# A change to a kernel

A Trainium2 kernel in Tile for eight cores. Each change is traced through the code before it is run; then its result is given, and at the end why.

## The inputs

From the reference program:

~~~python
D_MODEL = 1024
BATCH = 1
SEQ = 1024
DEPTH = 1
CTX_LEN = 256
GRID_W = 64
MIX_WIDTH = D_MODEL
POOL_WIDTH = MIX_WIDTH // 2
POOL_GROUPS = 4
POOL_GROUP_W = POOL_WIDTH // POOL_GROUPS
POOL_WINDOWS = (2, 4, 8, 16)
GLA_WIDTH = MIX_WIDTH - POOL_WIDTH
GLA_HEADS = 4
GLA_DV = GLA_WIDTH // GLA_HEADS
GLA_DK = GLA_DV // 2
GLA_QK = GLA_HEADS * GLA_DK
GATE_RANK = 16
GATE_NORM = 16.0
CHUNK = 32
N_EXPERTS = 16
N_GROUPS = 4
EXPERTS_PER_GROUP = N_EXPERTS // N_GROUPS
TOP_K = 2
D_EXPERT = D_MODEL // 2
MOE_BLOCK = 128
N_MOD = 6
EPS = 1e-6
IN_SPLITS = (POOL_WIDTH, POOL_WIDTH + GLA_QK, POOL_WIDTH + 2 * GLA_QK,
             POOL_WIDTH + 2 * GLA_QK + GLA_WIDTH, POOL_WIDTH + 2 * GLA_QK + 2 * GLA_WIDTH)
IN_WIDTH = IN_SPLITS[-1] + 2 * GATE_RANK
kernel_name = "hybrid_pool_gla_moe_prefix_dit"
_drawn_inputs = setup_float32
def setup_float32(seed: int = 0) -> dict:
    key = jax.random.key(0)
    ks = jax.random.split(key, 22)
    nrm = lambda kk, shape, scale: scale * jax.random.normal(kk, shape, jnp.float32)
    return {
        "x": nrm(ks[0], (BATCH, SEQ, D_MODEL), 1.0),
        "c": nrm(ks[1], (BATCH, D_MODEL), 1.0),
        "ctx": nrm(ks[2], (BATCH, CTX_LEN, D_MODEL), 1.0),
        "c_ctx": nrm(ks[3], (D_MODEL,), 1.0),
        "w_mod": nrm(ks[4], (DEPTH, D_MODEL, N_MOD * D_MODEL), 0.5 * D_MODEL ** -0.5),
        "b_mod": nrm(ks[5], (DEPTH, N_MOD * D_MODEL), 0.02),
        "norm1": 1.0 + nrm(ks[6], (DEPTH, D_MODEL), 0.05),
        "norm2": 1.0 + nrm(ks[7], (DEPTH, D_MODEL), 0.05),
        "w_in": nrm(ks[8], (DEPTH, D_MODEL, IN_WIDTH), D_MODEL ** -0.5),
        "w_gk2": nrm(ks[9], (DEPTH, 2, GATE_RANK, GLA_QK), GATE_RANK ** -0.5),
        "b_gk": nrm(ks[10], (DEPTH, 2, GLA_QK), 0.5),
        "w_pool": nrm(ks[11], (DEPTH, POOL_GROUPS, POOL_GROUP_W, POOL_GROUP_W), POOL_GROUP_W ** -0.5),
        "pool_scale": 1.0 + nrm(ks[12], (DEPTH, POOL_WIDTH), 0.1),
        "gla_gain": 1.0 + nrm(ks[13], (DEPTH, GLA_DV), 0.05),
        "w_out": nrm(ks[14], (DEPTH, MIX_WIDTH, D_MODEL), MIX_WIDTH ** -0.5),
        "w_router": nrm(ks[15], (D_MODEL, N_EXPERTS), D_MODEL ** -0.5),
        "router_bias": nrm(ks[16], (N_EXPERTS,), 0.01),
        "w1": nrm(ks[17], (DEPTH, N_EXPERTS, D_MODEL, D_EXPERT), D_MODEL ** -0.5),
        "w3": nrm(ks[18], (DEPTH, N_EXPERTS, D_MODEL, D_EXPERT), D_MODEL ** -0.5),
        "w2": nrm(ks[19], (DEPTH, N_EXPERTS, D_EXPERT, D_MODEL), D_EXPERT ** -0.5),
        "norm_f": 1.0 + nrm(ks[20], (D_MODEL,), 0.05),
    }
def setup_float32(seed=0):
    import zlib
    import numpy as np
    out = dict(_drawn_inputs(seed))
    spreads = {}
    factors = {'ctx': 4.025, 'c_ctx': 4.714, 'gla_gain': 3.256}
    for name, (base, spread) in spreads.items():
        noise = np.random.default_rng([zlib.crc32(name.encode()), seed]).standard_normal(out[name].shape)
        drawn = base * np.exp(spread * noise) if base else spread * noise
        out[name] = __import__('jax').numpy.asarray(drawn.astype(out[name].dtype))
    for name, factor in factors.items():
        out[name] = (out[name] * factor).astype(out[name].dtype)
    return out
def setup_inputs():
    return {k: jnp.asarray(v).astype(jnp.bfloat16) for k, v in setup_float32(0).items()}
~~~

## The kernel

This version passes the check below. Parts that the changes do not touch are left out, as marked.

~~~python
import numpy as np
import ml_dtypes
from concourse import mybir, bass
from concourse.libnrt import PhysicalAddress, get_dma_mask_from_physical, logical_to_physical_core_id
ALL = ("core_a", "core_b", "hbm")
GRP = [list(range(8))]
BF = mybir.dt.bfloat16
F32 = mybir.dt.float32
I32 = mybir.dt.int32
ENG = (mybir.EngineType.PE, mybir.EngineType.Activation, mybir.EngineType.DVE, mybir.EngineType.Pool, mybir.EngineType.SP)
OP = mybir.AluOpType
AF = mybir.ActivationFunctionType
AX = mybir.AxisListType
CAP = 40
GROUPS = ((0, 16), (16, 16), (32, 8))
NJ = len(GROUPS)
WINDOWS = (2, 4, 8, 16)
BIG = 1e30
# ... lines 19 to 32 left out
def _tables():
# ... lines 34 to 36 left out
    ident = np.eye(128)
    kt = np.zeros((128, 2, 4, 128))
    qt = np.zeros((128, 2, 128))
    for d in range(2):
        cum = (s <= i) if d == 0 else (s >= i)
        for c in range(4):
            ref = (t <= 32 * c + 15) if d == 0 else (t >= 32 * c + 16)
            kk = ref[:, None].astype(float) - cum
            valid = (t < 32 * (c + 1)) if d == 0 else (t >= 32 * c)
            kt[:, d, c, :] = kk * valid[None, :]
            cols = slice(32 * c, 32 * c + 32)
            qt[:, d, cols] = cum[:, cols].astype(float) - ref[:, None]
    kst = np.stack([(s > i), (s < i)], 1).astype(float)
    mask = np.stack([(s <= i), (s >= i)], 1).astype(float)
    iota = np.tile(1.0 + np.arange(CAP)[None, :], (128, 1)).astype(float)
    early = np.concatenate([ident, np.ones((128, 128))], 1)
    late = np.concatenate([
        kst.reshape(128, -1), kt.reshape(128, -1), qt.reshape(128, -1), mask.reshape(128, -1), iota], 1)
    rows = np.zeros((8, 128, 4, 8, 2))
    cols = np.zeros((128, 5, 128))
    p = np.arange(128)
    for g, w in enumerate(WINDOWS):
        rm, cm = _box(16, w), _box(64, w)
        for a in range(8):
            for j in range(8):
                for q in range(2):
                    rows[a, :, g, j, q] = rm[2 * j + p // 64, 2 * a + q]
# ... lines 64 to 66 left out
    return early.astype(bf), late.astype(bf), rows.reshape(8, 128, -1).astype(bf), cols.reshape(128, -1).astype(bf)
def kernel(tc, ins, outs):
    nc = tc.nc
    V, A, T, G, S = nc.vector, nc.scalar, nc.tensor, nc.gpsimd, nc.sync
# ... lines 71 to 74 left out
    rows_d = nc.inline_tensor(rows_np, name="rows_tab")
    cols_d = nc.inline_tensor(cols_np, name="cols_tab")
    def bc(ap, shape):
        return ap.to_broadcast(shape)
    def after(load, inst):
# ... lines 80 to 86 stand in the diff
            return ps.tile(shape, dt, tag="b", name=name)
        def warmup(n):
            w = bank([128, 256], name="wb")
            for _ in range(n):
                T.matmul(w[:], ident, early[:], start=True, stop=True)
        def sload(dst, src, eng=None):
            return (eng or S).dma_start(out=dst, in_=src)
        m1g = rx.tile([128, 8, 32], F32, name="m1g")
        m2g = rx.tile([128, 8, 32], F32, name="m2g")
# ... lines 96 to 102 stand in the diff
        def preload(func, src=None):
            A.activation(warm[:, 1:2], warm[:, 0:1] if src is None else src, func)
        preload(AF.Tanh)
        cp = sb.tile([2, 128], BF, name="cp")
        sload(cp[0:1, :], ins["c"][:, :])
        sload(cp[1:2, :], ins["c_ctx"][:].rearrange("(o p) -> o p", o=1), A)
        wm1 = sb.tile([128, 2048], BF, tag="wm1", name="wm1")
        sload(wm1[:], ins["w_mod"][0, :, 0:2048])
        early = sb.tile([128, 256], BF, name="early")
        sload(early[:], early_d[:, :], A)
        xt = sb.tile([128, 1024], BF, name="xt")
        sload(xt[:], ins["x"][0, :, :])
        ct = sb.tile([32, 1024], BF, name="ct")
        sload(ct[:], ins["ctx"][0, :, :], A)
        ident = early[:, 0:128]
        ones = early[:, 128:256]
        vp = sb.tile([69, 128], BF, name="vp")
        sload(vp[0:48, :], ins["b_mod"][0, :].rearrange("(a p) -> a p", p=128), G)
        sload(vp[48:56, :], ins["norm1"][0, :].rearrange("(a p) -> a p", p=128), G)
        winQK = sb.tile([128, 8, 512], BF, tag="W0", name="winQK")
        def load_win(lo, hi, tag, nm):
            t = winQK[:, :, lo - 512:hi - 512] if tag == "W0" else sb.tile([128, 8, hi - lo], BF, tag=tag, name="win" + nm)
            return t, sload(t[:], ins["w_in"][0, :, lo:hi].rearrange("(k p) f -> p k f", p=128))
        sload(vp[56:64, :], ins["norm2"][0, :].rearrange("(a p) -> a p", p=128))
        sload(vp[64:68, :], ins["pool_scale"][0, :].rearrange("(a p) -> a p", p=128))
        sload(vp[68:69, :], ins["gla_gain"][:, :])
        winR, _ = load_win(2048, 2080, "WR", "R")
        w2g = sb.tile([33, 512], BF, name="w2g")
        V.memset(w2g[:], 0.0)
        sload(w2g[0:16, 0:256], ins["w_gk2"][0, 0, :, :])
        sload(w2g[16:32, 256:512], ins["w_gk2"][0, 1, :, :])
        sload(w2g[32:33, :], ins["b_gk"][:, :, :].rearrange("o n k -> o (n k)"), G)
# ... lines 135 to 140 left out
        IOTA = late[:, 1792:1792 + CAP]
# ... lines 142 to 145 left out
        ss = sb.tile([128, 1], F32, name="ss")
        ssc = sb.tile([32, 1], F32, name="ssc")
        rT = sb.tile([33, 160], BF, name="rT")
        V.memset(rT[32:33, :], 1.0)
        mone = sb.tile([128, 1], F32, name="mone")
# ... lines 151 to 159 stand in the diff
        colt = sb.tile([128, 5, 128], BF, name="colt")
        wpool = sb.tile([128, 4, 128], BF, name="wpool")
        wr = sb.tile([128, 8, 16], BF, name="wr")
        rbias = sb.tile([128, 16], BF, name="rbias")
        wouth = [sb.tile([128, 4, 1024], BF, tag=f"og{i}", name=f"wout{i}") for i in range(2)]
        normfb = sb.tile([128, 1024], BF, name="normfb")
        pid = S.partition_id()
        gates["m1"] = sload(rowt[:], rows_d[bass.ds(pid, 1), :, :].rearrange("o p f -> (o p) f"))
        winK, _ = load_win(768, 1024, "W0", "K")
        winV, _ = load_win(1024, 1536, "W1", "V")
        sload(late[:, 0:256], late_d[:, 0:256])
        sload(colt[:], cols_d[:, :].rearrange("p (g f) -> p g f", g=5))
        winU, _ = load_win(0, 512, "W2", "U")
        sload(late[:, 256:], late_d[:, 256:])
        winQ, _ = load_win(512, 768, "W0", "Q")
        sload(rbias[:], ins["router_bias"][:].rearrange("(o e) -> o e", o=1).to_broadcast([128, 16]))
        sload(wpool[:], ins["w_pool"][0, :, :, :].rearrange("g c d -> c g d"))
        sload(wr[:], ins["w_router"][:, :].rearrange("(k p) f -> p k f", p=128))
        winG, gates["kv"] = load_win(1536, 2048, "W3", "G")
        gates["sn"] = sload(wm2[:], ins["w_mod"][0, :, 2048:6144])
        for half in range(2):
            for q in range(2):
# ... lines 182 to 189 stand in the diff
                r = free.pop(0)
                inc = cc.remote_dma_broadcast_einops(dst, src_, remote_sem=r, **{mode: pat})
                cc.wait_inc(r, inc, acquire=[dst])
            th0 = wk.tile([2, 128], F32, name="th0")
            A.activation(th0[:], cp[:], AF.Tanh, scale=0.5)
            preload(AF.Softplus, th0[0:1, 0:1])
            cs = wk.tile([2, 128], F32, name="cs")
            V.scalar_tensor_tensor(cs[:], th0[:], 1.0, cp[:], OP.add, OP.mult)
            csb = wk.tile([2, 128], BF, name="csb")
            V.tensor_scalar(csb[:], cs[:], 0.5, None, OP.mult)
            pc = bank([128, 2], F32)
            T.matmul(pc[:], csb[:], ident[0:2, 0:2], start=True, stop=True)
# ... lines 202 to 208 left out
            after(gates["m1"], cTi)
            gather(m1g[:], m1[:], "R p f -> S p R f", "repeat")
            def rstd_of(ss, n, width, nm):
                p = ss.shape[0]
                m = wk.tile([p, width], F32, name=nm + "_m")
                V.tensor_scalar(m[:], ss, 1.0 / n, 1e-6, OP.mult, OP.add)
                r = sb.tile([p, width], F32, name=nm)
                G.tensor_tensor(r[:], m[:], mhalf[0:p, 0:width], OP.pow)
                return r
            junk = wk.tile([128, 1024], BF, tag="junk", name="junk")
            A.activation(junk[:], xt[:], AF.Square, accum_out=ss[:, 0:1])
            rsx = rstd_of(ss[:, 0:1], 1024.0, 1, "rsx")
            junk2 = wk.tile([32, 1024], BF, tag="junk2", name="junk2")
            A.activation(junk2[:], ct[:], AF.Square, accum_out=ssc[:])
            rsc = rstd_of(ssc[:], 1024.0, 1, "rsc")
            xn = sb.tile([128, 1024], BF, tag="xn", name="xn")
            V.tensor_scalar(xn[:], xt[:], rsx[:, 0:1], None, OP.mult)
            pv = bank([128, 69], F32)
            T.matmul(pv[:], vp[:], ident[0:69, 0:69], start=True, stop=True)
# ... lines 228 to 232 left out
            cn = sb.tile([32, 1024], BF, tag="cn", name="cn")
            V.tensor_scalar(cn[:], ct[:], rsc[0:32, 0:1], None, OP.mult)
            warmup(10)
            px = [bank([128, 4, 128], BF, name=f"px{i}") for i in range(2)]
            pcx = bank([128, 8, 32], BF, name="pcx")
            for k in range(8):
                T.transpose(px[k % 2][:, k // 2, 0:128], xn[:, k * 128:(k + 1) * 128], ident)
            for k in range(8):
                T.transpose(pcx[:, k, :], cn[:, k * 128:(k + 1) * 128], ident[0:32, 0:32])
            pxr = bank([128, 8, 128], BF)
            for k in range(8):
                T.transpose(pxr[:, k, :], xt[:, k * 128:(k + 1) * 128], ident)
            warmup(4)
            m1r = wk.tile([128, 16, 2], F32, name="m1r")
            V.tensor_reduce(m1r[:].rearrange("p a b -> p (a b)"), m1g[:].rearrange("p r f -> p f r"), AX.X, OP.add)
            mA = sb.tile([128, 8, 2], F32, name="mA")
            mB = sb.tile([128, 8, 2], F32, name="mB")
            b1 = bc(bm[:, 0:16].rearrange("p (a o) -> p a o", o=1), [128, 16, 2])
            n1p = wk.tile([128, 8, 2], F32, name="n1p")
            V.scalar_tensor_tensor(n1p[:], b1[:, 8:16, :], 1.0, bc(n1T.rearrange("p (a o) -> p a o", o=1), [128, 8, 2]), OP.add, OP.mult)
            V.tensor_tensor(mA[:], m1r[:, 8:16, :], bc(n1T.rearrange("p (a o) -> p a o", o=1), [128, 8, 2]), OP.mult)
            V.tensor_tensor(mA[:], mA[:], n1p[:], OP.add)
            V.tensor_tensor(mB[:], m1r[:, 0:8, :], b1[:, 0:8, :], OP.add)
            hcf = wk.tile([128, 8, 32], F32, tag="junk2", name="hcf")
            V.tensor_tensor(hcf[:], pcx[:], bc(mA[:, :, 1:2], [128, 8, 32]), OP.mult)
            hc_ = sb.tile([128, 8, 32], BF, name="hc_")
            G.tensor_tensor(hc_[:], hcf[:], bc(mB[:, :, 1:2], [128, 8, 32]), OP.add)
            hx = []
            for k in range(8):
                h = sb.tile([128, 128], BF, name=f"hx{k}")
                pk_ = px[k % 2][:, k // 2, 0:128]
                if k % 2 == 0:
                    V.tensor_scalar(h[:], pk_, mA[:, k, 0:1], mB[:, k, 0:1], OP.mult, OP.add)
                else:
                    A.activation(h[:], pk_, AF.Identity, bias=mB[:, k, 0:1], scale=mA[:, k, 0:1])
                hx.append(h)
            xT = sb.tile([128, 8, 128], BF, name="xT")
            pr = bank([32, 160])
            for k in range(8):
                T.matmul(pr[:, 0:128], winR[:, k, :], hx[k][:], start=(k == 0), stop=(k == 7), skip_group_check=True)
            for k in range(8):
                T.matmul(pr[:, 128:160], winR[:, k, :], hc_[:, k, :], start=False, stop=(k == 7), skip_group_check=True)
# ... lines 275 to 277 left out
            V.tensor_scalar(negi[:], ident, -1.0, None, OP.mult)
# ... lines 279 to 297 left out
            def rows_of(g):
                G.tensor_tensor(rowm[:, g * 16:g * 16 + 16, :], bc(colt[:, 4:5, 0:64], [128, 16, 64]),
                                bc(rowt[:, g * 16:g * 16 + 16].rearrange("p (a o) -> p a o", o=1), [128, 16, 64]), OP.mult)
# ... lines 301 to 305 left out
            for x_, (sp, n) in enumerate(((spx, 128), (spc, 32))):
                for d in range(2):
                    T.matmul(pe[x_][:, d, :], KST[0:n, d, 0:n], sp[:, d * 256:(d + 1) * 256], start=True, stop=True)
            ptot = bank([128, 2, 4])
            for x_, (sp, n) in enumerate(((spx, 128), (spc, 32))):
                for c4 in range(4):
                    T.matmul(ptot[:, x_, c4:c4 + 1], sp[:, c4 * 128:(c4 + 1) * 128], ones[0:n, 0:1], start=True, stop=True)
# ... lines 313 to 317 left out
            for x_, n in enumerate((128, 32)):
                ek = wk.tile([n, 2, 256], BF, tag=("ea0", "ek1")[x_], name=f"ek{x_}")
                A.activation(ek[:], pe[x_][:], AF.Exp, scale=-1.0 / 16.0)
                eks.append(ek)
            for x_ in range(2):
                A.activation(kvw[:, x_, :, :, :, 32],
                             bc(ptot[:, x_, :].rearrange("p (d a o) -> p d a o", d=2, o=1), [128, 2, 2, 4]), AF.Exp, scale=-1.0 / 16.0)
            khx = wk.tile([128, 2, 256], BF, tag="ea1", name="khx")
            V.tensor_tensor(khx[:], eks[0][:], bc(pkx[:].rearrange("p (o f) -> p o f", o=1), [128, 2, 256]), OP.mult)
# ... lines 327 to 340 left out
            def state(x_, a):
# ... lines 342 to 348 left out
                dst = kvs[:, a * 4:a * 4 + 4, x_, :, 0:32].rearrange("p q d c -> p d q c")
# ... lines 350 to 361 left out
            for c4 in range(4):
# ... lines 363 to 372 left out
                eas.append((ea, eb))
# ... lines 374 to 386 left out
            A.copy(u[:], pu[:])
            qk(0)
            kts = [sb.tile([128, 4, 128], BF, tag=f"kt{c4}", name=f"kt{c4}") for c4 in range(4)]
            qts = [sb.tile([128, 2, 128], BF, name=f"qt{c4}") for c4 in range(4)]
            def key(c4, eng):
                eng.tensor_tensor(kts[c4][:], eas[c4][0][:], bc(kT[:, c4 % 2:c4 % 2 + 1, :], [128, 4, 128]), OP.mult)
            key(0, G)
            gather(ug[:], u[:], "R p f -> S p R f", "repeat")
            key(1, G)
            af = sb.tile([128, 8, 4], F32, name="af")
            V.tensor_copy(af[:], kvr[:].rearrange("p r x d c -> p r (x d) c")[:, :, :, 32])
# ... lines 398 to 400 left out
            def chain_step(d, o, p_, a_, kv_):
                V.scalar_tensor_tensor(o, p_, a_, kv_, OP.mult, OP.add)
            order = [list(range(8)), list(range(7, -1, -1))]
            prev = [kvr[:, order[d][0], 1, d, 0:32] for d in range(2)]
            for i in range(1, 8):
                for d in range(2):
                    n = order[d][i]
                    o = sst_[d][i % 2][:] if i < 7 else sf[:, d, order[d][0], :]
                    chain_step(d, o, prev[d], af[:, n, 2 + d:3 + d], kvr[:, n, 1, d, 0:32])
                    prev[d] = o
            for i in range(7):
                for d in range(2):
                    n = order[d][i]
                    o = sf[:, d, order[d][i + 1], :]
                    chain_step(d, o, prev[d], af[:, n, d:d + 1], kvr[:, n, 0, d, 0:32])
# ... lines 416 to 418 left out
            gather(snr[:].rearrange("p r d c -> p r (d c)"), sns[:].rearrange("p r d c -> p r (d c)"), "R p S f -> S p R f", "rearrange")
            tick = sb.tile([1, 1], F32, name="tick")
            after(gates["sn"], G.memset(tick[:], 0.0))
            key(2, V)
            key(3, V)
            for c4 in range(4):
                V.tensor_tensor(qts[c4][:], eas[c4][1][:], bc(qT[:, c4 % 2:c4 % 2 + 1, :], [128, 2, 128]), OP.mult)
# ... lines 426 to 431 left out
            for d in range(2):
                for par in range(2):
# ... lines 434 to 440 left out
                    V.tensor_tensor(sT[:], pp[:], bc(MASK[:, d:d + 1, :], [128, 2, 128]), OP.mult)
                    sTs[d, par] = sT
            sg = wk.tile([128, 512], F32, tag="f2k2", name="sg")
            V.scalar_tensor_tensor(sg[:], thg[:], 1.0, pg[:], OP.add, OP.mult)
            po = [bank([128, 2, 128], name="po0"), bank([128, 2, 128], name="po1")]
            for par in range(2):
                for pair in range(2):
                    h = pair * 2 + par
                    for d in range(2):
                        T.matmul(po[par][:, pair, :], sTs[d, par][:, pair, :], vsl(h),
                                 start=(d == 0 and pair == 0), stop=False, skip_group_check=True)
            for par in range(2):
                for pair in range(2):
                    for d in range(2):
                        T.matmul(po[par][:, pair, :], qts[d * 2 + pair][64 * par:64 * par + 64, 1, :],
                                 snr[64 * par:64 * par + 64, pair * 4:pair * 4 + 4, d, :], start=False, stop=(d == 1), skip_group_check=True)
            sso = sb.tile([128, 4], F32, name="sso")
            for par in range(2):
                for pair in range(2):
                    jk = wk.tile([128, 128], BF, name="jk")
                    acc = sso[:, 2 * pair + par:2 * pair + par + 1]
                    A.activation(jk[:], po[par][:, pair, :], AF.Square, accum_out=acc)
            rso = rstd_of(sso[:], 128.0, 4, "rso")
            ppool = bank([128, 4, 128])
            for g in range(4):
                for j in range(8):
                    T.matmul(ppool[:, g, :], rowm[:, (g * 8 + j) * 2:(g * 8 + j) * 2 + 2, :].rearrange("p a b -> p (a b)"),
                             ug[:, j, g * 128:(g + 1) * 128], start=(j == 0), stop=(j == 7))
            pr1 = sb.tile([128, 4, 128], BF, name="pr1")
            after(gates[1, 0], A.copy(pr1[:], ppool[:]))
# ... lines 471 to 474 left out
            A.copy(m2[:], pm2[:])
            gather(m2g[:], m2[:], "R p f -> S p R f", "repeat")
# ... lines 477 to 490 left out
            for h in range(4):
                T.transpose(pgl[:, h, :], gl[:, h, :], ident)
# ... lines 493 to 496 left out
            V.tensor_tensor(mixP[:], pm[:], bc(psT.rearrange("p (a o) -> p a o", o=1), [128, 4, 128]), OP.mult)
            warmup(8)
            m2v = sb.tile([128, 32], F32, name="m2v")
            V.tensor_reduce(m2v[:], m2g[:].rearrange("p r f -> p f r"), AX.X, OP.add)
            G.tensor_tensor(m2v[:], m2v[:], bm[:, 16:48], OP.add)
            gx1, sx2, gx2 = m2v[:, 0:8], m2v[:, 8:16], m2v[:, 24:32]
            A2 = sb.tile([128, 8], F32, name="A2")
            G.tensor_tensor(A2[:], m2v[:, 16:24], n2T, OP.mult)
            G.tensor_tensor(A2[:], A2[:], n2T, OP.add)
            wr2 = sb.tile([128, 8, 16], F32, name="wr2")
            G.tensor_tensor(wr2[:], wr[:], bc(A2[:].rearrange("p (k o) -> p k o", o=1), [128, 8, 16]), OP.mult)
            lbt = wk.tile([128, 8, 16], F32, name="lbt")
            G.tensor_tensor(lbt[:], wr[:], bc(sx2.rearrange("p (k o) -> p k o", o=1), [128, 8, 16]), OP.mult)
            gd = wk.tile([128, 8, 128], BF, tag="junk", name="gd")
            G.tensor_tensor(gd[:], bc(ident.rearrange("p (o f) -> p o f", o=1), [128, 8, 128]),
                            bc(gx2.rearrange("p (k o) -> p k o", o=1), [128, 8, 128]), OP.mult)
# ... lines 513 to 522 stand in the diff
            w13s, w2s = [], []
            def load_expert(e, dsts, who):
                lds = [sload(t[:], ins[nm][0, bass.ds(who, 1), :, :].rearrange("o (k p) f -> p (o k) f", p=128))
                       for t, nm in zip(dsts, ("w1", "w3", "w2"))]
                return lds[0]
            def expert_tiles(e, nm):
                return [sb.tile([128, 8, 512], BF, tag=("W0", "W1", "W2", "W3")[2 * e + i], name=f"{nm}up{e}{i}") for i in range(2)] + \
                    [sb.tile([128, 4, 1024], BF, tag=("wm2", "rowm")[e], name=f"{nm}dn{e}")]
            def own_expert(e):
                t = expert_tiles(e, "own")
                w13s.extend(t[0:2])
# ... lines 534 to 548 stand in the diff
            for dch in range(8):
                V.scalar_tensor_tensor(x2T[dch // 4][:, dch % 4, :], py[dch // 4][:, dch % 4, :], gx1[:, dch:dch + 1], xT[:, dch, :], OP.mult, OP.add)
            A.activation(sq[0][:], x2T[0][:], AF.Square)
            for q in range(2):
                A.activation(sq[1][:, 2 * q:2 * q + 2, :], x2T[1][:, 2 * q:2 * q + 2, :], AF.Square)
            for hf in range(2):
                A.copy(x2b[hf][:], x2T[hf][:])
            plg = bank([128, 16])
            pss = bank([128, 1])
# ... lines 558 to 567 stand in the diff
            for k in range(8):
                T.transpose(pxt[k // 4][:, (k % 4) * 128:(k % 4 + 1) * 128], x2b[k // 4][:, k % 4, :], ident)
            z = wk.tile([128, 16], F32, name="z")
            V.scalar_tensor_tensor(z[:], plg[:], rs2[:, 0:1], lb[:], OP.mult, OP.add)
            s0 = wk.tile([128, 4, 4], F32, name="s0")
            A.activation(s0[:].rearrange("p a b -> p (a b)"), z[:], AF.Tanh, scale=0.5)
            for hf in range(2):
                A.activation(x2n[hf][:], pxt[hf][:], AF.Copy, scale=rs2[:, 0:1])
            sbz = sb.tile([128, 4, 4], F32, name="sbz")
            V.scalar_tensor_tensor(sbz[:], s0[:], 0.5, rb5[:], OP.mult, OP.add)
            prs = wk.tile([128, 4, 6], F32, name="prs")
# ... lines 579 to 596 stand in the diff
            V.max(m8[:], v16[:].rearrange("p a b -> p (a b)"))
            V.tensor_copy(rp[:, 0:2], m8[:, 0:2])
            vr = wk.tile([128, 4, 4], F32, name="vr")
            V.match_replace(vr[:].rearrange("p a b -> p (a b)"), rp[:], v16[:].rearrange("p a b -> p (a b)"), BIG)
            sel = sb.tile([128, 4, 4], BF, name="sel")
            V.scalar_tensor_tensor(sel[:], vr[:], 0.5 * BIG, bc(gs[:], [128, 4, 4]), OP.is_gt, OP.mult)
            self_ = sel[:].rearrange("p a b -> p (a b)")
            warmup(16)
            ppos = bank([128, 16])
            T.matmul(ppos[:], TRI, self_, start=True, stop=True)
            pcnt = bank([1, 16])
# ... lines 608 to 620 stand in the diff
            G.tensor_tensor(wsel[:], s1_[:], self_, OP.mult)
            wsum = wk.tile([128, 1], F32, name="wsum")
            wjk = wk.tile([128, 16], BF, name="wjk")
            A.activation(wjk[:], wsel[:], AF.Copy, accum_out=wsum[:])
            wn = sb.tile([128, 16], BF, name="wn")
# ... lines 626 to 655 stand in the diff
                for k in range(8):
                    pt = bank([128, 128])
                    T.matmul(pt[:], x2n[k // 4][:, (k % 4) * 128:(k % 4 + 1) * 128], ident, start=True, stop=True)
                    V.tensor_scalar(xo[:, k, :], pt[:], A2[:, k:k + 1], sx2[:, k:k + 1], OP.mult, OP.add)
                with tc.For_i(0, 16, 1) as ei:
                    ce = nc.values_load(cnti[0:1, bass.ds(ei, 1)], engines=ENG, min_val=0, max_val=128)
                    with tc.If(ce > CAP):
                        far = expert_tiles(1, "far")
                        load_expert(1, far, ei)
                        colb = wk.tile([128, 128], BF, tag="jk", name="colb")
                        V.tensor_scalar(colb[:], ones, ovw[:, bass.ds(ei, 1)], None, OP.mult)
                        prow = bank([128, 128])
                        T.matmul(prow[:], colb[:], ident, start=True, stop=True)
                        row = sb.tile([128, 128], F32, tag="rows", name="row")
                        V.tensor_copy(row[:], prow[:])
                        ho = sb.tile([128, 4, 128], BF, tag="cn", name="ho")
                        for hc in range(4):
                            q1 = bank([128, 128])
                            q3 = bank([128, 128])
                            for q_, w_ in ((q1, far[0]), (q3, far[1])):
                                for k in range(8):
                                    T.matmul(q_[:], w_[:, k, hc * 128:(hc + 1) * 128], xo[:, k, :], start=(k == 0), stop=(k == 7))
                            so = wk.tile([128, 128], F32, tag="so", name="so")
                            A.activation(so[:], q1[:], AF.Silu)
                            V.tensor_tensor(so[:], so[:], row[:], OP.mult)
                            V.tensor_tensor(ho[:, hc, :], so[:], q3[:], OP.mult)
                        for dch in range(8):
                            qy = bank([128, 128])
                            for hc in range(4):
                                T.matmul(qy[:], far[2][:, hc, dch * 128:(dch + 1) * 128], ho[:, hc, :], start=(hc == 0), stop=(hc == 3))
                            xd = x2T[dch // 4][:, dch % 4, :]
# ... lines 687 to 754 stand in the diff
                V.tensor_tensor(pn[1 - hf][:], p3s[1 - hf][:], normfb[:, (1 - hf) * 512:(2 - hf) * 512], OP.mult)
            sst = sb.tile([128, 1], F32, name="sst")
            V.tensor_tensor(sst[:], ssf[:, 0:1], ssf[:, 1:2], OP.add)
            rsf = rstd_of(sst[:], 1024.0, 1, "rsf")
            ot = [sb.tile([128, 512], BF, name=f"ot{i}") for i in range(2)]
            V.tensor_scalar(ot[0][:], pn[0][:], rsf[:, 0:1], None, OP.mult)
            A.activation(ot[1][:], pn[1][:], AF.Copy, scale=rsf[:, 0:1])
            for arm in tc.SwitchCoreId([mybir.EngineType.Pool]):
# ... lines 763 to 767 left out
                if rank == 0:
                    cc.wait_entry_barrier(synchronizes=[])
                    n = sum(bin(get_dma_mask_from_physical(phys(q), me)).count("1") for q in range(1, 8))
                    for i in range(2):
                        cc.wait_inc(cc.sems[i], n, acquire=[og[i][:]], expected_ns=1500)
                else:
                    pa = PhysicalAddress.from_phys(phys(0), node_id=arm.node_id_4)
                    for i in range(2):
                        cc.remote_dma(og[i][:, rank, :], ot[i][:], remote_sem=cc.sems[i], pid=pa.pnc, routing_id=pa.rid,
                                      dma_engine_mask=get_dma_mask_from_physical(me, phys(0)))
        ov = out[0, :, :].rearrange("(r p) f -> p r f", p=128)
        for i, eng in enumerate((S, A)):
            eng.dma_start(out=ov[:, 0, i * 512:(i + 1) * 512], in_=ot[i][:])
        for i, eng in enumerate((S, A)):
            eng.dma_start(out=ov[:, 1:8, i * 512:(i + 1) * 512], in_=og[i][:, 1:8, :])
~~~

## The check

Each version is built for the chip and then run in the instruction-level simulator with its race detector on. The run must end, and the outputs must be finite and agree with the reference within bounds. A version can fail by a data race, a semaphore race, a deadlock, NaN or inf, wrong values, a read of memory that it has not written, or a refusal by the build. The simulator fills memory that was never written with NaN and refuses most reads of bytes that still belong to an earlier tile. Tile gives a tile its slot at its first write; tiles of one tag take their slots in the order in which the code first writes them, while other ready work may be reordered; a deadlock over slots is found when the kernel is built.

## Change 1, to the kernel above

~~~diff
--- before.py
+++ after.py
@@ -80,7 +80,6 @@
         tc.add_manual_dep(load.ins, inst.ins.name,
                           mybir.DependencyInfo(mybir.DependencyClass.Sync, mybir.DependencyReason.DATA),
                           reason="load issue order")
-    NS = 2 * CAP
     with tc.sbuf_pool(name="rx", bufs=1) as rx, tc.sbuf_pool(name="sb", bufs=1) as sb, \
             tc.sbuf_pool(name="wk", bufs=1) as wk, tc.psum_pool(name="ps", bufs=8) as ps, tc.manual_schedule():
         def bank(shape, dt=F32, name="bank"):
@@ -96,7 +95,7 @@
         kvr = rx.tile([128, 8, 2, 2, 33], BF, name="kvr")
         snr = rx.tile([128, 8, 2, 32], BF, name="snr")
         ug = rx.tile([128, 8, 512], BF, name="ug")
-        xrecv = [rx.tile([128, 8, 4 * NS], BF, name=f"xrecv{i}") for i in range(2)]
+        xrecv = [[rx.tile([128, 8, 4 * CAP], BF, name=f"xrecv{e}{i}") for i in range(2)] for e in range(2)]
         yrt = [[rx.tile([8 * n, 1024], BF, name=f"yrecv{i}{c0}") for c0, n in GROUPS] for i in range(2)]
         warm = sb.tile([1, 2], F32, name="warm")
         V.memset(warm[:], 0.0)
@@ -151,9 +150,12 @@
         V.memset(mone[:], -1.0)
         rp = sb.tile([128, 8], F32, name="rp")
         V.memset(rp[:], -BIG)
-        w4 = sb.tile([128, 4], F32, name="w4")
-        for g in range(4):
-            V.memset(w4[:, g:g + 1], 4.0 - g)
+        rpg = sb.tile([128, 8], F32, name="rpg")
+        V.memset(rpg[:], -BIG)
+        gsc = sb.tile([128, 8], F32, name="gsc")
+        V.memset(gsc[:], -2.0 * BIG)
+        ncap = sb.tile([1, 1], F32, name="ncap")
+        V.memset(ncap[:], -float(CAP))
         gates = {}
         wm2 = sb.tile([128, 4096], BF, tag="wm2", name="wm2")
         rowt = sb.tile([128, 64], BF, name="rowt")
@@ -182,8 +184,8 @@
                 r0 = half * 512 + q * 256
                 ld = sload(wouth[half][:, q * 2:q * 2 + 2, :], ins["w_out"][0, r0:r0 + 256, :].rearrange("(k p) f -> p k f", p=128))
                 gates[half, q] = ld
-        with tc.collective(replica_groups=GRP, sems=7 + 2 * NJ,
-                           shared_outs=[m1g[:], m2g[:], kvr[:], snr[:], ug[:], xrecv[0][:], xrecv[1][:],
+        with tc.collective(replica_groups=GRP, sems=9 + 2 * NJ,
+                           shared_outs=[m1g[:], m2g[:], kvr[:], snr[:], ug[:], *[x_[:] for xs in xrecv for x_ in xs],
                                         *[y[:] for ys in yrt for y in ys]]) as cc:
             free = list(cc.sems)
             def gather(dst, src_, pat, mode):
@@ -513,10 +515,10 @@
             rb5 = sb.tile([128, 4, 4], F32, name="rb5")
             V.tensor_scalar(rb5[:].rearrange("p a b -> p (a b)"), rbias[:], 0.5, None, OP.add)
             py = [bank([128, 4, 128], name="py0"), bank([128, 4, 128], name="py1")]
-            def project(half):
+            def project(half, cs):
                 mx = (mixP, mixG)[half]
                 for dch in range(8):
-                    for c in range(4):
+                    for c in cs:
                         T.matmul(py[dch // 4][:, dch % 4, :], wouth[half][:, c, dch * 128:(dch + 1) * 128], mx[:, c, :],
                                  start=(half == 0 and c == 0 and dch % 4 == 0), stop=(half == 1 and c == 3), skip_group_check=True)
             preload(AF.Silu, gl[0:1, 0, 0:1])
@@ -534,15 +536,15 @@
                 w2s.append(t[2])
                 return load_expert(e, t, pid * 2 + e)
             own_expert(0)
-            project(0)
+            project(0, range(4))
+            project(1, range(2))
             lbs = sb.tile([128, 16], F32, name="lbs")
             V.tensor_reduce(lbs[:], lbt[:].rearrange("p k e -> p e k"), AX.X, OP.add)
             plb = bank([128, 16])
             T.matmul(plb[:], onesf[:], lbs[:], start=True, stop=True)
             lb = sb.tile([128, 16], F32, name="lb")
             A.copy(lb[:], plb[:])
-            project(1)
-            warmup(6)
+            project(1, range(2, 4))
             x2T = [wk.tile([128, 4, 128], F32, tag=("f2k", "f2k2")[i], name=f"x2T{i}") for i in range(2)]
             sq = [sb.tile([128, 4, 128], BF, tag="xn", name="sq0"), sb.tile([128, 4, 128], BF, tag="cn", name="sq1")]
             x2b = [sb.tile([128, 4, 128], BF, name=f"x2b{i}") for i in range(2)]
@@ -558,10 +560,14 @@
             def logits(ks):
                 for k in ks:
                     T.matmul(plg[:], x2T[k // 4][:, k % 4, :], wr2[:, k, :], start=(k == 0), stop=(k == 7))
+            def sums(ks):
+                for k in ks:
+                    T.matmul(pss[:], sq[k // 4][:, k % 4, :], ones[:, 0:1], start=(k == 0), stop=(k == 7))
             logits(range(4))
-            for k in range(8):
-                T.matmul(pss[:], sq[k // 4][:, k % 4, :], ones[:, 0:1], start=(k == 0), stop=(k == 7))
-            logits(range(4, 8))
+            sums(range(4))
+            logits(range(4, 6))
+            sums(range(4, 8))
+            logits(range(6, 8))
             rs2 = rstd_of(pss[:], 1024.0, 1, "rs2")
             x2n = [sb.tile([128, 512], BF, name=f"x2n{i}") for i in range(2)]
             pxt = [bank([128, 512], BF, name=f"pxt{i}") for i in range(2)]
@@ -579,18 +585,14 @@
             V.tensor_tensor(prs[:, :, 0:3], sbz[:, :, 0:3], sbz[:, :, 1:4], OP.add)
             V.tensor_tensor(prs[:, :, 3:5], sbz[:, :, 0:2], sbz[:, :, 2:4], OP.add)
             V.tensor_tensor(prs[:, :, 5:6], sbz[:, :, 0:1], sbz[:, :, 3:4], OP.add)
-            gsc = wk.tile([128, 4], F32, name="gsc")
-            V.tensor_reduce(gsc[:], prs[:], AX.X, OP.max)
-            gmax = wk.tile([128, 1], F32, name="gmax")
-            V.tensor_reduce(gmax[:], gsc[:], AX.X, OP.max)
-            gew = wk.tile([128, 4], F32, name="gew")
-            V.scalar_tensor_tensor(gew[:], gsc[:], gmax[:, 0:1], w4[:], OP.is_ge, OP.mult)
-            wmax = wk.tile([128, 1], F32, name="wmax")
-            V.tensor_reduce(wmax[:], gew[:], AX.X, OP.max)
+            V.tensor_reduce(gsc[:, 0:4], prs[:], AX.X, OP.max)
+            V.tensor_reduce(rpg[:, 0:1], prs[:], AX.XY, OP.max)
+            gew = wk.tile([128, 8], F32, name="gew")
+            V.match_replace(gew[:], rpg[:], gsc[:], BIG)
             gm = wk.tile([128, 4, 1], F32, name="gm")
-            V.tensor_scalar(gm[:, :, 0], gew[:], wmax[:, 0:1], -BIG, OP.not_equal, OP.mult)
+            V.tensor_scalar(gm[:, :, 0], gew[:, 0:4], 0.5 * BIG, -BIG, OP.is_le, OP.mult)
             gs = wk.tile([128, 4, 1], F32, name="gs")
-            V.tensor_scalar(gs[:, :, 0], gew[:], wmax[:, 0:1], None, OP.is_equal)
+            V.tensor_scalar(gs[:, :, 0], gew[:, 0:4], 0.5 * BIG, None, OP.is_gt)
             v16 = wk.tile([128, 4, 4], F32, name="v16")
             V.tensor_tensor(v16[:], sbz[:], bc(gm[:], [128, 4, 4]), OP.add)
             m8 = wk.tile([128, 8], F32, name="m8")
@@ -608,13 +610,11 @@
             T.matmul(pcnt[:], ones[:, 0:1], self_, start=True, stop=True)
             posm = sb.tile([128, 16], BF, name="posm")
             V.scalar_tensor_tensor(posm[:], ppos[:], 1.0, self_, OP.add, OP.mult)
-            P = [sb.tile([128, 8, CAP], BF, tag=f"kt{b}", name=f"P{b}") for b in range(2)]
-            for b in range(2):
-                V.tensor_tensor(P[b][:], bc(IOTA.rearrange("p (o f) -> p o f", o=1), [128, 8, CAP]),
-                                bc(posm[:, b * 8:b * 8 + 8].rearrange("p (e o) -> p e o", o=1), [128, 8, CAP]), OP.is_equal)
-            cnti = sb.tile([1, 17], I32, name="cnti")
-            V.tensor_copy(cnti[:, 0:16], pcnt[:])
-            V.tensor_reduce(cnti[:, 16:17], pcnt[:], AX.X, OP.max)
+            P = [sb.tile([128, 8, CAP], BF, tag=f"kt{e}", name=f"P{e}") for e in range(2)]
+            def slots(e):
+                V.tensor_tensor(P[e][:], bc(IOTA.rearrange("p (o f) -> p o f", o=1), [128, 8, CAP]),
+                                bc(posm[:].rearrange("p (r e o) -> p e r o", e=2, o=1)[:, e], [128, 8, CAP]), OP.is_equal)
+            slots(0)
             s1_ = wk.tile([128, 16], F32, name="s1_")
             G.tensor_scalar(s1_[:], s0[:].rearrange("p a b -> p (a b)"), 0.5, 0.5, OP.mult, OP.add)
             wsel = sb.tile([128, 16], F32, name="wsel")
@@ -626,30 +626,94 @@
             wrec = wk.tile([128, 1], F32, name="wrec")
             G.tensor_tensor(wrec[:], wsum[:], mone[:], OP.pow)
             G.tensor_tensor(wn[:], wsel[:], bc(wrec[:], [128, 16]), OP.mult)
-            warmup(8)
-            xsend = [sb.tile([128, 8, 4 * NS], BF, tag=f"xs{i}", name=f"xsend{i}") for i in range(2)]
-            for hf in range(2):
-                for kk in range(4):
-                    k = hf * 4 + kk
-                    for b in range(2):
-                        pd = bank([128, 4, NS])
+            cnti = sb.tile([1, 17], I32, name="cnti")
+            over = wk.tile([1, 17], F32, name="over")
+            A.copy(cnti[:, 0:16], pcnt[:])
+            A.activation(over[:, 0:16], pcnt[:], AF.Relu, bias=ncap[:], accum_out=over[:, 16:17])
+            A.copy(cnti[:, 16:17], over[:, 16:17])
+            warmup(5)
+            xsend = [[sb.tile([128, 8, 4 * CAP], BF, name=f"xsend{e}{i}") for i in range(2)] for e in range(2)]
+            for e in range(2):
+                for hf in range(2):
+                    for kk in range(4):
+                        k = hf * 4 + kk
+                        pd = bank([128, 8, CAP])
                         T.matmul(pd[:].rearrange("p a b -> p (a b)"), x2n[hf][:, kk * 128:(kk + 1) * 128],
-                                 P[b][:].rearrange("p e f -> p (e f)"), start=True, stop=True)
-                        dst = xsend[hf][:, b * 4:b * 4 + 4, kk * NS:(kk + 1) * NS]
-                        who = (V, A, V, A, V, A, V, A)[kk * 2 + b]
-                        if who is A:
+                                 P[e][:].rearrange("p e f -> p (e f)"), start=True, stop=True)
+                        dst = xsend[e][hf][:, :, kk * CAP:(kk + 1) * CAP]
+                        if k % 2 == 0:
+                            V.tensor_scalar(dst, pd[:], A2[:, k:k + 1], sx2[:, k:k + 1], OP.mult, OP.add)
+                        else:
                             xi = A.activation(dst, pd[:], AF.Identity, bias=sx2[:, k:k + 1], scale=A2[:, k:k + 1])
-                        else:
-                            who.tensor_scalar(dst, pd[:], A2[:, k:k + 1], sx2[:, k:k + 1], OP.mult, OP.add)
-                gather(xrecv[hf][:], xsend[hf][:], "R p S f -> S p R f", "rearrange")
+                    if e == 0 and hf == 0:
+                        slots(1)
+                    gather(xrecv[e][hf][:], xsend[e][hf][:], "R p S f -> S p R f", "rearrange")
             gx2b = sb.tile([128, 1024], BF, tag="wm1", name="gx2b")
             for hf in range(2):
                 pgb = bank([128, 512])
                 T.matmul(pgb[:], ones, gd[:, hf * 4:hf * 4 + 4, :].rearrange("p a f -> p (a f)"), start=True, stop=True)
                 A.copy(gx2b[:, hf * 512:(hf + 1) * 512], pgb[:])
             warmup(12)
-            ov = nc.values_load(cnti[0:1, 16:17], engines=ENG, min_val=0, max_val=128)
-            with tc.If(ov > CAP):
+            after(own_expert(1), xi)
+            sload(normfb[:], ins["norm_f"][:].rearrange("(o e) -> o e", o=1).to_broadcast([128, 1024]))
+            Pw = []
+            for e_ in range(2):
+                for j, (c0, n) in enumerate(GROUPS):
+                    pw = sb.tile([128, 8, n], BF, name=f"Pw{e_}{j}")
+                    V.tensor_tensor(pw[:], P[e_][:, :, c0:c0 + n],
+                                    bc(wn[:].rearrange("p (r e a) -> p e r a", e=2, a=1)[:, e_], [128, 8, n]), OP.mult)
+                    Pw.append(pw)
+            PTt = sb.tile([128, 2, NJ, 128], BF, name="PTt")
+            PT = [PTt[0:8 * n, e_, j, :] for e_ in range(2) for j, (c0, n) in enumerate(GROUPS)]
+            og = [sb.tile([128, 8, 512], BF, tag=f"og{i}", name=f"og{i}") for i in range(2)]
+            for i in range(2):
+                G.memset(og[i][:], 0.0)
+            for e in range(2):
+                xe = [xrecv[e][hf][:].rearrange("p r (k c) -> p k r c", k=4) for hf in range(2)]
+                hTt = [sb.tile([128, 4, 8, n], BF, name=f"hTt{e}{c0}") for c0, n in GROUPS]
+                hb = {}
+                def up(hc, ks):
+                    if hc not in hb:
+                        hb[hc] = (bank([128, 8, CAP], name="p1"), bank([128, 8, CAP], name="p3"))
+                    for i in range(2):
+                        for k in ks:
+                            T.matmul(hb[hc][i][:], w13s[2 * e + i][:, k, hc * 128:(hc + 1) * 128], xe[k // 4][:, k % 4],
+                                     start=(k == 0), stop=(k == 7))
+                ahead = 3 if e == 0 else 0
+                for hc in range(ahead):
+                    up(hc, range(4))
+                if e == 0:
+                    ppt = bank([128, 2, NJ, 128], BF, name="ppt")
+                    for e_ in range(2):
+                        for j, (c0, n) in enumerate(GROUPS):
+                            T.transpose(ppt[0:8 * n, e_, j, :], Pw[e_ * NJ + j][:].rearrange("p r a -> p (r a)"), ident)
+                    A.copy(PTt[:, :, 0:2, :], ppt[:, :, 0:2, :])
+                    A.copy(PTt[0:64, :, 2, :], ppt[0:64, :, 2, :])
+                for hc in range(4):
+                    up(hc, range(4 if hc < ahead else 0, 8))
+                    p1, p3 = hb[hc]
+                    s1 = wk.tile([128, 8, CAP], BF, name=f"s1{hc % 2}")
+                    A.activation(s1[:], p1[:], AF.Silu)
+                    for j, (c0, n) in enumerate(GROUPS):
+                        V.tensor_tensor(hTt[j][:, hc], s1[:, :, c0:c0 + n], p3[:, :, c0:c0 + n], OP.mult)
+                for j, (c0, n) in enumerate(GROUPS):
+                    ysend = sb.tile([8 * n, 1024], BF, tag=f"ys{j}", name=f"ysend{e}{j}")
+                    for hf in range(2):
+                        pyy = bank([8 * n, 512])
+                        for hc in range(4):
+                            T.matmul(pyy[:], hTt[j][:, hc].rearrange("p r a -> p (r a)"), w2s[e][:, hc, hf * 512:(hf + 1) * 512], start=(hc == 0), stop=(hc == 3))
+                        V.tensor_tensor(ysend[:, hf * 512:(hf + 1) * 512], pyy[:], gx2b[0:8 * n, hf * 512:(hf + 1) * 512], OP.mult)
+                    gather(yrt[e][j][:], ysend[:], "R (S a) f -> S (R a) f", "rearrange")
+            p3s = [bank([128, 512], name="p3a"), bank([128, 512], name="p3b")]
+            def back(e, j):
+                for hf in range(2):
+                    T.matmul(p3s[hf][:], PT[e * NJ + j], yrt[e][j][:, hf * 512:(hf + 1) * 512],
+                             start=(e == 0 and j == 0), stop=(e == 1 and j == NJ - 1), skip_group_check=True)
+            for e in range(2):
+                for j in range(NJ - e):
+                    back(e, j)
+            ov = nc.values_load(cnti[0:1, 16:17], engines=ENG, min_val=0, max_val=2048)
+            with tc.If(ov > 0):
                 ovw = wk.tile([128, 16], F32, name="ovw")
                 V.scalar_tensor_tensor(ovw[:], posm[:], float(CAP), wn[:], OP.is_gt, OP.mult)
                 xo = sb.tile([128, 8, 128], BF, tag="xn", name="xo")
@@ -687,68 +751,13 @@
                             V.scalar_tensor_tensor(xd, qy[:], gx2[:, dch:dch + 1], xd, OP.mult, OP.add)
                 for hf in range(2):
                     A.copy(x2b[hf][:], x2T[hf][:])
-            after(own_expert(1), xi)
-            sload(normfb[:], ins["norm_f"][:].rearrange("(o e) -> o e", o=1).to_broadcast([128, 1024]))
-            Pw = []
-            for e_ in range(2):
-                for j, (c0, n) in enumerate(GROUPS):
-                    pw = sb.tile([128, 8, n], BF, name=f"Pw{e_}{j}")
-                    for b in range(2):
-                        V.tensor_tensor(pw[:, b * 4:b * 4 + 4, :], P[b][:].rearrange("p (r e) c -> p e r c", e=2)[:, e_, :, c0:c0 + n],
-                                        bc(wn[:].rearrange("p (r e a) -> p e r a", e=2, a=1)[:, e_, b * 4:b * 4 + 4, :], [128, 4, n]), OP.mult)
-                    Pw.append(pw)
-            PTt = sb.tile([128, 2, NJ, 128], BF, name="PTt")
-            PT = [PTt[0:8 * n, e_, j, :] for e_ in range(2) for j, (c0, n) in enumerate(GROUPS)]
-            og = [sb.tile([128, 8, 512], BF, tag=f"og{i}", name=f"og{i}") for i in range(2)]
-            for i in range(2):
-                G.memset(og[i][:], 0.0)
-            for e in range(2):
-                xe = [xrecv[hf][:].rearrange("p r (k e c) -> p k e r c", k=4, e=2) for hf in range(2)]
-                hTt = [sb.tile([128, 4, 8, n], BF, name=f"hTt{e}{c0}") for c0, n in GROUPS]
-                hb = {}
-                def up(hc, ks):
-                    if hc not in hb:
-                        hb[hc] = (bank([128, 8, CAP], name="p1"), bank([128, 8, CAP], name="p3"))
-                    for i in range(2):
-                        for k in ks:
-                            T.matmul(hb[hc][i][:], w13s[2 * e + i][:, k, hc * 128:(hc + 1) * 128], xe[k // 4][:, k % 4, e],
-                                     start=(k == 0), stop=(k == 7))
-                ahead = 3 if e == 0 else 0
-                for hc in range(ahead):
-                    up(hc, range(4))
-                if e == 0:
-                    ppt = bank([128, 2, NJ, 128], BF, name="ppt")
-                    for e_ in range(2):
-                        for j, (c0, n) in enumerate(GROUPS):
-                            T.transpose(ppt[0:8 * n, e_, j, :], Pw[e_ * NJ + j][:].rearrange("p r a -> p (r a)"), ident)
-                    A.copy(PTt[:, :, 0:2, :], ppt[:, :, 0:2, :])
-                    A.copy(PTt[0:64, :, 2, :], ppt[0:64, :, 2, :])
-                for hc in range(4):
-                    up(hc, range(4 if hc < ahead else 0, 8))
-                    p1, p3 = hb[hc]
-                    s1 = wk.tile([128, 8, CAP], BF, name=f"s1{hc % 2}")
-                    A.activation(s1[:], p1[:], AF.Silu)
-                    for j, (c0, n) in enumerate(GROUPS):
-                        V.tensor_tensor(hTt[j][:, hc], s1[:, :, c0:c0 + n], p3[:, :, c0:c0 + n], OP.mult)
-                for j, (c0, n) in enumerate(GROUPS):
-                    ysend = sb.tile([8 * n, 1024], BF, tag=f"ys{j}", name=f"ysend{e}{j}")
-                    for hf in range(2):
-                        pyy = bank([8 * n, 512])
-                        for hc in range(4):
-                            T.matmul(pyy[:], hTt[j][:, hc].rearrange("p r a -> p (r a)"), w2s[e][:, hc, hf * 512:(hf + 1) * 512], start=(hc == 0), stop=(hc == 3))
-                        V.tensor_tensor(ysend[:, hf * 512:(hf + 1) * 512], pyy[:], gx2b[0:8 * n, hf * 512:(hf + 1) * 512], OP.mult)
-                    gather(yrt[e][j][:], ysend[:], "R (S a) f -> S (R a) f", "rearrange")
         with tc.collective(replica_groups=GRP, shared_outs=[og[0][:], og[1][:]], sems=2, stream="fin") as cc:
-            p3s = [bank([128, 512], name="p3a"), bank([128, 512], name="p3b")]
             ssf = sb.tile([128, 2], F32, name="ssf")
             pn = [wk.tile([128, 512], F32, tag="f2k", name="pn0"), wk.tile([128, 512], F32, tag="f2k2", name="pn1")]
             for hf in range(2):
                 for k in range(4):
-                    T.matmul(p3s[hf][:, k * 128:(k + 1) * 128], x2b[hf][:, k, :], ident, start=(k == 0), stop=False, skip_group_check=True)
-            for e in range(2):
-                for j in range(NJ):
-                    for hf in range(2):
-                        T.matmul(p3s[hf][:], PT[e * NJ + j], yrt[e][j][:, hf * 512:(hf + 1) * 512], start=False, stop=(e == 1 and j == NJ - 1), skip_group_check=True)
+                    T.matmul(p3s[hf][:, k * 128:(k + 1) * 128], x2b[hf][:, k, :], ident, start=False, stop=False, skip_group_check=True)
+            back(1, NJ - 1)
             for hf in range(2):
                 jf = wk.tile([128, 512], BF, tag=("junk", "junk2")[hf], name=f"jf{hf}")
                 A.activation(jf[:], p3s[hf][:], AF.Square, accum_out=ssf[:, hf:hf + 1])
~~~

### Trace

1. Hunks in the diff's order.
 - `NS` is deleted.
 - `xrecv` goes from two tiles [128,8,320] to four [128,8,160] in `rx`.
 - `w4` goes; `rpg`, `gsc` [128,8] and `ncap` [1,1] arrive with memsets.
 - The collective takes `9 + 2 * NJ` semaphores and four `xrecv` outputs.
 - `project` takes a column list and half 1 is split 2+2 around `plb`; one warmup goes.
 - The `pss` sums are interleaved with `logits`.
 - Group choice uses `match_replace`.
 - `P` is indexed by expert parity, built by `slots(e)` on tags kt0 and kt1.
 - `cnti` and the new `over` are written by the scalar engine.
 - `xsend` becomes four tiles without tags xs0/xs1; dispatch makes four gathers.
 - `own_expert(1)`, `Pw` and the expert loop move ahead of the `If`, whose test becomes `ov > 0`.
 - `p3s` opens before the `If`: five `back` calls precede it and one follows.

2. Do the semaphores suffice? Each `gather` pops one. The printed calls are m1g, ug, snr, m2g, four xrecv and six yrt. The shared outputs add kvr, whose call is in left-out lines. That makes 5 + 4 + 6 = 15, and `9 + 2 * NJ` with NJ = 3 is 15. Before, 5 + 2 + 6 = 13 = 7 + 6, so the same count fits. Each gather of this collective keeps its own semaphore, so no gather's wait can be met by another gather's increments.

3. Is the dispatch indexing consistent between sender and receiver? `posm[:].rearrange("p (r e o) -> p e r o", e=2, o=1)[:, e]` is [128,8,1], with entry r equal to `posm[2r+e]`. `P[e][:, r, c]` therefore selects the token at slot c of expert 2r+e, which rank r owns (`pid * 2 + e`).
 - `pd` is [128,8,40]: 320 fp32, 1280 bytes, inside one 2 KiB bank, as the Trainium skill's PSUM page requires of one matmul output.
 - First trip (e=0, k=0) writes columns 0:40 of `xsend[0][0]` on V. A middle trip (e=0, k=5) has kk=1 and writes 40:80 of `xsend[0][1]` on A. The last (e=1, k=7) writes 120:160 of `xsend[1][1]` on A. All 160 columns are filled before each gather.
 - The receiver's "p r (k c) -> p k r c" with k=4 gives [128,8,40] per k, matching `p1`. Source rank r and slot c agree with `P`.

4. Is `P[1]` written before use? `slots(1)` is called after the gather-0 chunks (e == 0 and hf == 0). The first reader of `P[1]` is the e=1 matmul, later in the code. `Pw` with e_=1 comes after both. P needs 640 bytes against the 1024-byte `kts` on the same tags; `kts` readers precede. `Pw[e_][:, r, a]` multiplies `P[e_][:, r, c0+a]` by `wn[2r+e_]`; shapes are [128,8,n] on both sides. The group closes.

5. Does `match_replace` give the same group? `rpg` holds the max over all 24 pair sums in column 0 and -1e30 in columns 1 to 7. `gsc` holds four group maxima and -2e30 in 4 to 7, so -1e30 matches nothing. Column 0 equals bit for bit one of the four maxima, since max does not round. One match becomes 1e30. On a tie the old weights 4-g took the lowest g; replacing the first match also gives the lowest. Then `is_gt` 0.5e30 yields 1 for the chosen group, and `is_le` times -BIG yields -1e30 for the others and zero for it. -2e30 fits fp32. All `prs` columns are written (0:3, 3:5, 5:6), and both memsets precede on V. The existing `vr` call uses the same operand kinds, 8 match values against 16 data; here 8 against 8. Legality of `AX.XY` over a [128,4,6] tile into [128,1]: both axes are free dimensions, the direction in which the skill's vector page says the engine reduces.

6. Is the overflow count right? `over[:, 0:16]` is relu(count - 40) with bias `ncap` on one partition, and `accum_out` writes column 16. The ss code likewise uses `accum_out` on unset memory, so it overwrites. The copy to int32 takes small exact integers. `ov > 0` holds exactly when some count exceeds 40, the old condition. At most 256 choices exist, so 2048 bounds it. Columns 0:16 of `cnti` are still filled for the loop. The scalar engine may read PSUM.

7. Is `project` still a proper accumulation? In `py[0]`, the start flag falls on dch=0, c=0, half 0 alone; dch=1, c=0 finds its bits clear and overwrites. `project(1, range(2))` adds c=0,1 and the later call c=2,3, with stop at c=3. Could `mixG` be unwritten at the earlier point? Every line between the two old calls is printed and none writes it; `(mixP, mixG)[half]` needed the name already in `project(0)`. So its writer stands earlier. `plb` uses a separate bank.

8. `sums(range(4))`, `logits(4,5)`, `sums(4..7)`, `logits(6,7)`: start at k=0 and stop at k=7 each once, in `pss` and `plg`, two live tiles and so two banks. Clearing bits in one leaves the other.

9. Does the `If`, now later, collide with tags? `far` takes W2, W3 and rowm, the slots of own expert 1. Their last readers are the e=1 `up` and `pyy` matmuls, all before the `If` in code, so the slots can be released without needing anything after it. `xo` (xn) and `ho` (cn) follow `sq`, long read. `own_expert(1)` waits on `xi`, the k=7 activation of e=1, which depends on no own-expert tile. No cycle is found.

10. Does `p3s`, held across the `If`, exhaust PSUM? All expert banks are read before. Two of eight are held, leaving six; inside, the widest set is `q1` and `q3` plus a `prow`, `pt` or `qy`. Slots come from free ones, so a held bank does not stall the eight `pt` tiles. Before it, e=0 holds six ahead banks plus `ppt`, as before; the next pair fits in the eighth bank and the one that `ppt` leaves after its two copies.

11. Is the sum in `p3s` complete? `back(0,0)` starts both banks over 512 columns and 128 partitions. Then (0,1), (0,2), (1,0), (1,1). After the `If` come the x2b identity matmuls with `start=False`, adding onto set bits, and `back(1,2)` with stop. Six terms plus residual, each once. Other banks' `first_mm` inside the `If` clears only their own bank. `x2b` is rewritten inside the `If` before that read, and stands from earlier otherwise. `PT` j=2 reads only 0:64, which are written.

12. Cross-core waits: y sends now precede a core's overflow work, and only the "fin" collective follows it. A core in the `If` delays but does not block others for ever.

13. Space: xsend 4 × 2560 bytes equals 2 × 5120, and xrecv likewise; small tiles add little. Whether a left-out line also used tag xs0, or `NS`, is not shown.

14. Weighing: no fault was found. The riskiest new access is the PSUM accumulation in `p3s` spanning the `If`; `start=(e == 0 and j == 0)` with `start=False` afterwards closes it. The residual doubt lies in the builder's acceptance of the `XY` reduction and of the bank held over a dynamic loop. The forecast is that the version passes.

Verdict before the run: it passes the check (chance of passing: 84 in 100).

### Result

The version deadlocked.

~~~text
concourse.bass_interp.DeadlockException: Deadlock detected!
Tile bank_1502 (needed by I-1498, BassTileConditionalBlock from kernel.py::716) is waiting for a slot of tag 'b' of pool 'ps' (bufs=8); only 2 of that tag's slots are held (by p3a_1472, p3b_1473), but this control-flow block can't start until as many are free as its body uses.
If the tiles on a line above must be live at the same time, raise bufs= for their tag or give some of them another tag.
Core 0, ins I-1705, InstRemoteDMABroadcastHostgenTriggerAnt from kernel.py::754 deadlocked waiting for instruction I-1498, BassTileConditionalBlock from kernel.py::716 to start in instruction I-1705
Core 0, ins I-1706, InstRegisterAlu from kernel.py::754 deadlocked waiting for instruction I-1705, InstRemoteDMABroadcastHostgenTriggerAnt from kernel.py::754 to start in instruction I-1706
Core 0, ins I-1710, InstMatmult from kernel.py::759 deadlocked waiting for instruction I-1702, InstTensorCopy from kernel.py::753 to complete in instruction I-1710
Core 0, ins I-1710, InstMatmult from kernel.py::759 deadlocked waiting for instruction I-1498, BassTileConditionalBlock from kernel.py::716 to start in instruction I-1710
Core 0, ins I-1711, InstMatmult from kernel.py::759 deadlocked waiting for instruction I-1702, InstTensorCopy from kernel.py::753 to complete in instruction I-1711
Core 0, ins I-1711, InstMatmult from kernel.py::759 deadlocked waiting for instruction I-1710, InstMatmult from kernel.py::759 to start in instruction I-1711
Core 0, ins I-1712, InstMatmult from kernel.py::759 deadlocked waiting for instruction I-1710, InstMatmult from kernel.py::759 to start in instruction I-1712
Core 0, ins I-1713, InstMatmult from kernels/ti
~~~

## Trying a fix

The message says that the block at line 716, the overflow `If`, cannot start: it needs more slots of tag 'b' than the six left beside `p3a_1472` and `p3b_1473`. The entries for lines 753, 754 and 759 only wait behind it. Its body names 25 banks: eight `pt`, one `prow`, eight of `q1` and `q3`, eight `qy`. The change writes `p3s` by five `back` calls before the `If` and reads it after, so two of eight slots stay held, and the block, which can't start until as many are free as its body uses, up to `bufs`, waits for ever. Step 10 counted only overlapping lifetimes. A repair that keeps `p3s` ahead of the `If` must keep the body within six. Hoisting `pt`, the `q1`/`q3` pair and `qy` out of their loops leaves five tiles. Moving `back` behind the `If` would undo the change's purpose; all eight banks share this tag. The message's last line is cut.

~~~diff
--- before.py
+++ after.py
@@ -718,6 +718,6 @@
                 V.scalar_tensor_tensor(ovw[:], posm[:], float(CAP), wn[:], OP.is_gt, OP.mult)
                 xo = sb.tile([128, 8, 128], BF, tag="xn", name="xo")
+                pt = bank([128, 128])
                 for k in range(8):
-                    pt = bank([128, 128])
                     T.matmul(pt[:], x2n[k // 4][:, (k % 4) * 128:(k % 4 + 1) * 128], ident, start=True, stop=True)
                     V.tensor_scalar(xo[:, k, :], pt[:], A2[:, k:k + 1], sx2[:, k:k + 1], OP.mult, OP.add)
@@ -734,7 +734,7 @@
                         V.tensor_copy(row[:], prow[:])
                         ho = sb.tile([128, 4, 128], BF, tag="cn", name="ho")
+                        q1 = bank([128, 128])
+                        q3 = bank([128, 128])
                         for hc in range(4):
-                            q1 = bank([128, 128])
-                            q3 = bank([128, 128])
                             for q_, w_ in ((q1, far[0]), (q3, far[1])):
                                 for k in range(8):
@@ -744,6 +744,6 @@
                             V.tensor_tensor(so[:], so[:], row[:], OP.mult)
                             V.tensor_tensor(ho[:, hc, :], so[:], q3[:], OP.mult)
+                        qy = bank([128, 128])
                         for dch in range(8):
-                            qy = bank([128, 128])
                             for hc in range(4):
                                 T.matmul(qy[:], far[2][:, hc, dch * 128:(dch + 1) * 128], ho[:, hc, :], start=(hc == 0), stop=(hc == 3))
~~~

Five bank tiles at most, even if none were released inside the block, fit the six free slots. Each reused tile is rewritten by a matmul with its start flag, after the previous reader, an order Tile tracks; every group has ended by then. No space is added. The remaining risk is a slot count that goes by something other than tiles, or a second fault hidden behind the deadlock, such as a tag still held at the moved block. Passing is likely. Chance of passing: 83 in 100.

The patched version passed the check.

The run confirms that five bank tiles in the body fit beside the two held ones; the patched version was not run on a chip. The patch cures the fault for the check and keeps `p3s` ahead of the `If`. It gives up overlap inside the overflow block, where each rewrite of a bank waits for its reader. No hoist was tested alone. The other place is the five `back` calls, which could follow the block; that would take back this one part of the change and leave its other parts standing.

## Why change 1 failed

An `If` is scheduled as one unit, so where none of its tiles of a tag holds a slot yet, as with tag 'b' here, its whole demand on that tag, counted up to `bufs`, has to be free when it starts; apart from that cap, the message itself states this rule. The held banks cannot be given up first, because their readers, the `Square` activations and the multiplications into `pn`, come after the block and depend on `x2b`, which the block rewrites.

Before the change `p3s` was first written after the `If`, so it held no slot when the block began.

On a chip. The build stops while the instructions are being ordered, so no program exists and nothing reaches a chip.

On a chip. The build stops while the instructions are being ordered, so no program exists and nothing reaches a chip.

The trace in hindsight. Step 10 reached the place and closed it wrongly: "Slots come from free ones, so a held bank does not stall the eight `pt` tiles." It assumed that an `If` can start with whatever slots are free, its tiles taking and releasing them one by one, as in straight code. The eight `pt` calls, `bufs=8` and two banks read again after the block were all printed; 8 + 2 > 8 was one sum away.

Step 9's "No cycle is found" looked at the SBUF tags only. Step 14 listed "the bank held over a dynamic loop" as a residual doubt, yet named the accumulation flags in `p3s` as what closes the risk; those flags say nothing about slots. The counts in steps 2, 3 and 4 hold up on recounting.

To carry over. When a change makes a PSUM tile live across a Tile `If`, add the slots held over the block to the slots of that tag that the body may use. The number of that tag's tiles in the body, up to `bufs`, is a safe upper bound; the few that must be live at once inside it are not.
